# A change to a kernel

A Trainium2 kernel in raw Bass. Each change is traced through the code before it is run; then its result is given, and at the end why.

## The inputs

From the reference program:

~~~python
D_MODEL = 1024
BATCH = 1
SEQ = 512
DEPTH = 1
A_HEADS = 8
A_KV_HEADS = 2
A_HEAD_DIM = 64
WINDOW = 128
BLOCK = 128
N_BUCKETS = 32
MAX_DISTANCE = 128
B_HEADS = 4
B_KEY_DIM = 64
B_VAL_DIM = 128
B_RANK = 16
GATE_TAU = 16.0
CHUNK = 64
N_GROUPS = 4
EXPERTS_PER_GROUP = 8
TOP_K = 2
D_EXPERT = 256
EPS = 1e-6
NEG_INF = -1e30
IN_SPLITS = (
    A_HEADS * A_HEAD_DIM,
    A_KV_HEADS * A_HEAD_DIM,
    A_KV_HEADS * A_HEAD_DIM,
    B_HEADS * B_KEY_DIM,
    B_HEADS * B_KEY_DIM,
    B_HEADS * B_VAL_DIM,
    B_HEADS * B_VAL_DIM,
    B_RANK,
    D_MODEL,
    D_MODEL,
)
IN_WIDTH = sum(IN_SPLITS)
kernel_name = "hybrid_swa_gla_hier_moe_encoder"
_drawn_inputs = setup_inputs
def setup_inputs(seed: int = 0) -> dict:
    key = jax.random.key(seed)
    ks = jax.random.split(key, 22)
    f32 = jnp.float32
    def nrm(k, shape, scale):
        return jax.random.normal(k, shape, f32) * scale
    bk = B_HEADS * B_KEY_DIM
    return {
        "x": nrm(ks[0], (BATCH, SEQ, D_MODEL), 1.0),
        "w_in": nrm(ks[1], (DEPTH, D_MODEL, IN_WIDTH), D_MODEL ** -0.5),
        "rel_bias": nrm(ks[2], (N_BUCKETS, A_HEADS), 0.5),
        "attn_sink": nrm(ks[3], (DEPTH, A_HEADS), 0.5),
        "gla_wr_fwd": nrm(ks[4], (DEPTH, B_RANK, bk), B_RANK ** -0.5),
        "gla_br_fwd": nrm(ks[5], (DEPTH, bk), 0.1),
        "gla_wr_bwd": nrm(ks[6], (DEPTH, B_RANK, bk), B_RANK ** -0.5),
        "gla_br_bwd": nrm(ks[7], (DEPTH, bk), 0.1),
        "gla_norm": 1.0 + nrm(ks[8], (DEPTH, B_VAL_DIM), 0.01),
        "w_branch_a": nrm(ks[9], (DEPTH, A_HEADS * A_HEAD_DIM, D_MODEL), (A_HEADS * A_HEAD_DIM) ** -0.5),
        "w_branch_b": nrm(ks[10], (DEPTH, B_HEADS * B_VAL_DIM, D_MODEL), (B_HEADS * B_VAL_DIM) ** -0.5),
        "w_out": nrm(ks[11], (DEPTH, D_MODEL, D_MODEL), D_MODEL ** -0.5),
        "norm_mix": 1.0 + nrm(ks[12], (DEPTH, D_MODEL), 0.01),
        "norm_ffn": 1.0 + nrm(ks[13], (DEPTH, D_MODEL), 0.01),
        "router_group_w": nrm(ks[14], (DEPTH, D_MODEL, N_GROUPS), D_MODEL ** -0.5),
        "router_group_b": nrm(ks[15], (DEPTH, N_GROUPS), 0.01),
        "router_expert_w": nrm(ks[16], (DEPTH, D_MODEL, N_GROUPS * EXPERTS_PER_GROUP), D_MODEL ** -0.5),
        "router_expert_b": nrm(ks[17], (DEPTH, N_GROUPS * EXPERTS_PER_GROUP), 0.01),
        "expert_w_gate": nrm(ks[18], (DEPTH, N_GROUPS, EXPERTS_PER_GROUP, D_MODEL, D_EXPERT), D_MODEL ** -0.5),
        "expert_w_up": nrm(ks[19], (DEPTH, N_GROUPS, EXPERTS_PER_GROUP, D_MODEL, D_EXPERT), D_MODEL ** -0.5),
        "expert_w_down": nrm(ks[20], (DEPTH, N_GROUPS, EXPERTS_PER_GROUP, D_EXPERT, D_MODEL), D_EXPERT ** -0.5),
        "norm_final": 1.0 + nrm(ks[21], (D_MODEL,), 0.01),
    }
def setup_inputs(seed=0):
    import zlib
    import numpy as np
    out = dict(_drawn_inputs(seed))
    spreads = {}
    factors = {'attn_sink': 28.272,
     'gla_br_bwd': 2.861,
     'gla_norm': 17.917,
     'router_group_b': 44.267,
     'router_expert_b': 14.642,
     'norm_final': 30.056,
     'rel_bias': 2.855,
     'norm_ffn': 4.923}
    for name, (base, spread) in spreads.items():
        noise = np.random.default_rng([zlib.crc32(name.encode()), seed]).standard_normal(out[name].shape)
        drawn = base * np.exp(spread * noise) if base else spread * noise
        out[name] = __import__('jax').numpy.asarray(drawn.astype(out[name].dtype))
    for name, factor in factors.items():
        out[name] = (out[name] * factor).astype(out[name].dtype)
    return out
~~~

## The kernel

This version passes the check below. Parts that the changes do not touch are left out, as marked.

~~~python
import math
from contextlib import ExitStack
import numpy as np
import concourse.bass as bass
from concourse import mybir
F32 = mybir.dt.float32
F32R = mybir.dt.float32r
BF16 = mybir.dt.bfloat16
I32 = mybir.dt.int32
U32 = mybir.dt.uint32
ALU = mybir.AluOpType
ACT = mybir.ActivationFunctionType
AX = mybir.AxisListType.X
P = 128
SEQ = 512
D = 1024
NT = SEQ // P
KC = D // P
# ... lines 19 to 23 left out
GH, GK, GV, RANK = 4, 64, 128, 16
HALF = P // 2
TAU = 16.0
NG, NE = 4, 8
EXPERTS = NG * NE
FE = 256
# ... lines 30 to 35 left out
BG_AT = BV_AT + GH * GV
R_AT = BG_AT + GH * GV
NGRP = 4
GW = TOKW // NGRP
GATE_A, GATE_B = TOK0 + TOKW, TOK0 + TOKW + D
SLOTS = 64
PAIRS = EXPERTS // 2
LAST = PAIRS - 2
# ... lines 44 to 46 left out
CONST = {}
# ... lines 48 to 50 left out
    CONST[_name] = (_at, _at + _w)
    _at += _w
CONST_W = _at
IDENT = CONST["ident"][0]
# ... lines 55 to 89 left out
def hybrid_encoder(nc, x, w_in, rel_bias, attn_sink, wr_f, br_f, wr_b, br_b, gla_norm, w_a, w_b, w_out,
                   norm_mix, norm_ffn, rg_w, rg_b, re_w, re_b, e_gate, e_up, e_down, norm_final,
                   c_mat, c_onehot, c_mask, out):
    hn_dram = nc.dram_tensor("hn_rows", (SEQ, D), F32).ap()
    z_dram = nc.dram_tensor("expert_rows", (2 * SEQ, D), F32).ap()
    v_dram = nc.dram_tensor("bias_by_distance", (HEADS, 512), F32).ap()
    ctx = ExitStack()
    with ctx:
        def sb(name, shape, dt=F32):
            return ctx.enter_context(nc.sbuf_tensor(name, shape, dt))
        def sem(name):
            return ctx.enter_context(nc.semaphore(name))
        def place_at(at, name, width, dt=F32):
            with ExitStack() as gap:
# ... lines 104 to 112 stand in the diff
        gcol = sb("gcol", [P, KC])
        row_norms = sb("row_norms", [P, 6, NT])
        ss, rstd, ss2, rstd2, ss3, rstd3 = (row_norms[:, i_, :] for i_ in range(6))
        softmax = sb("softmax", [P, 4, 2])
        mx, nmx, den, esk = (softmax[:, i_, :] for i_ in range(4))
        dec = sb("dec", [P, GH, 2 * NT])
        between = sb("between", [P, GH, NT - 1])
        oss, ors = sb("oss", [P, NT, GH]), sb("ors", [P, NT, GH])
        half = sb("half", [P, GH])
        lg = sb("lg", [P, NT, NG + EXPERTS])
        rs = sb("rs", [P, 8, NT])
# ... lines 124 to 136 left out
        WSLOT = 2 * (3 * D * FE) // P
        PART = WSLOT // 6
        XH, XL = 0, KC * 512
        YA = XL + KC * 512
# ... lines 141 to 165 left out
        JOBW = KC * GW
# ... lines 167 to 191 left out
        MG = at_
        mg = v3(place_at(at_, "merged", KC * 512), 512)
        at_ += KC * 512
        YB = at_
# ... lines 196 to 224 left out
        unit_base = actf[:, EXPERTS // 2:EXPERTS // 2 + 1].bitcast(BF16)
        turned_lg = place_at(YA + 2 * WSLOT + D, "turned_logits", SEQ)
        BOTH = HALF + NG + EXPERTS
        LT_BANK = {0: 0, 2: 2, 3: 4}
        both_halves = place_at(YA + 2 * WSLOT + D + SEQ, "both_halves", NG + EXPERTS)
        slot01 = place_at(YA, "slots01", 2 * WSLOT)
        slot2a, slot2b = place_at(MG, "slot2a", 2 * PART), place_at(RING2, "slot2b", 5 * PART)
        slot2c, slot2d = place_at(YA + 2 * WSLOT, "slot2c", PART), place_at(XL + 2 * D, "slot2d", PART)
        slot2e = place_at(2 * D, "slot2e", PART)
        assert YA + 2 * WSLOT + PART <= MG
        assert RING2 + 4 * PART >= END_ALL
# ... lines 236 to 245 stand in the diff
                      [(n_, 1), (n_, 2), (n_ + 1, 0)] if n_ + 1 < PAIRS else [(n_, 1), (n_, 2)])
# ... lines 247 to 258 stand in the diff
        xgT = v3(place_at(0, "xgT", D), P)
        y_sb = place_at(D, "y", D)[:, :]
        h_silu, h_sb = place_at(SMALL, "h_silu", FE)[:, :], place_at(SMALL + FE, "h_sb", FE)[:, :]
        hT = v3(place_at(SMALL + 2 * FE, "hT", 2 * P), P)
        zt = place_at(YA + WSLOT, "zt", NT * 2 * D)[:, :].rearrange("p (t w n) -> p t w n", t=NT, w=2)
        gfin = place_at(YA + WSLOT + NT * 2 * D, "gfin", D)[:, :]
        junk3 = place_at(YA + WSLOT + NT * 2 * D + D, "squares3", D)
        ylast = [[place_at(MG + (2 * i_ + j_) * D, f"ylast{i_}{j_}", D, F32R)[:, :] for j_ in range(2)] for i_ in range(2)]
        spare = YA + WSLOT + NT * 2 * D + 2 * D
        owner = v3(place_at(spare, "owner", 2 * SEQ, F32R), SEQ)
        two_rows = place_at(spare + 2 * SEQ, "two_rows", P // 2)[:, :]
        assert spare + 2 * SEQ + P // 2 <= YA + 2 * WSLOT
# ... lines 271 to 275 left out
        TABLE, WEIGHTS = slice(256, 384), slice(384, 512)
# ... lines 277 to 299 left out
        m_in = [[s[f"{m}{k}"] for m in ("gate_in", "up_in", "down_in")] for k in range(4)]
# ... lines 301 to 311 left out
        def job_view(w, J):
            n = {"q": 256, "k": P, "tok": GW}[jobs[J][0]]
            at = (J % 2) * JOBW
# ... lines 315 to 337 left out
        def unit_used(eng, u):
            kind, side, j = units[u]
            if kind == "gate":
                eng.wait_ge(s["gate_done"], KC * side + j + 1)
            elif kind == "branch":
# ... lines 343 to 353 stand in the diff
        block = ctx.enter_context(nc.Block())
        def key_blocks(b):
            return list(range(max(0, b - 1), min(NT, b + 2)))
# ... lines 357 to 359 left out
        TOK_HALVES = {i: k for k, i in enumerate(i for i in range(NI - 1) if i not in QUIET)}
        assert len(TOK_HALVES) == 6 * NT
# ... lines 362 to 364 left out
        FB, TB, SCB = (5, 6), (4, 0), (7, 1)
# ... lines 366 to 376 left out
        def _(sp):
            def small_loads():
                wr_v = wr[0:RANK, :].rearrange("r (h d k) -> r d h k", h=GH, d=2)
                br_v = wr[RANK:RANK + 1, :].rearrange("r (h d k) -> r d h k", h=GH, d=2)
                small = [(wr_v[:, 0], wr_f.rearrange("r (h k) -> r h k", h=GH)),
                         (wr_v[:, 1], wr_b.rearrange("r (h k) -> r h k", h=GH)),
# ... lines 383 to 389 stand in the diff
                         (rb[:, NG:], re_b.partition_broadcast(P))]
                for dst, src in small:
                    sp.dma_start(dst, src).then_inc(s["small_in"], 16)
            for t in range(NT):
                sp.dma_start(x_in[:, t, :], x[t * P:(t + 1) * P, :]).then_inc(s[f"rows_in{t}"], 16)
                if t == 0:
                    sp.dma_start(K["ident"], c_mat[:, IDENT:IDENT + P]).then_inc(s["ident_in"], 16)
            for k in range(2 * len(jobs)):
# ... lines 398 to 400 left out
                if k == RAWS:
# ... lines 402 to 404 left out
                    sp.dma_start(cst[:, IDENT + P:], c_mat[:, IDENT + P:]).then_inc(s["const_in"], 16)
                    sp.dma_start(cst[:, 0:IDENT], c_mat[:, 0:IDENT]).then_inc(s["const_in"], 16)
# ... lines 407 to 413 left out
                else:
                    at = K0 if what[0] == "k" else TOK0 + GW * what[1]
                    n = P if what[0] == "k" else GW
                    sp.dma_start(dst, w_rows[:, cs, at:at + n]).then_inc(raw1_in[k % RAWS], 16)
            def load_unit(u):
# ... lines 419 to 422 left out
                if kind == "gate":
                    at = (GATE_A, GATE_B)[side] + P * j
                    sp.dma_start(dst.rearrange("p (c n) -> p c n", c=KC), w_rows[:, :, at:at + P]).then_inc(to, 16)
# ... lines 426 to 431 left out
                        sp.dma_start(d4[kv * DH:(kv + 1) * DH, :, :], rows.rearrange("(g d) n -> d g n", d=DH)).then_inc(to, 16)
                else:
                    sp.dma_start(dst.rearrange("p (c n) -> p c n", c=4),
# ... lines 435 to 441 stand in the diff
                    for e in range(2):
                        sp.dma_start(ring[EXTRA[2 * m + e]], (g_rows, u_rows, d_rows)[m][:, bass.ds(2 * pair + e, 1), :].rearrange(
                            "p e n -> p (e n)")).then_inc(m_in[1][m], 16)
# ... lines 445 to 451 stand in the diff
            for u in range(2):
                load_unit(u)
            for i in range(ZERO_PIECES):
# ... lines 455 to 458 left out
            load_part(6)
# ... lines 460 to 462 left out
            sp.wait_ge(s["br_done"], KC)
            sp.dma_start(gffn, norm_ffn.partition_broadcast(P)).then_inc(s["gain_in"], 16)
            for u in range(FREE, len(units)):
# ... lines 466 to 481 stand in the diff
            sp.wait_ge(s["lo_done"], HALVES + len(units))
            load_part(18)
            store_rows(0)
# ... lines 485 to 487 left out
            for t in range(2, NT):
                load_part(16 + t - 2)
                store_rows(t)
            sp.wait_ge(s["rl_done"], 4)
            load_part(21)
            sp.wait_ge(s["rl_done"], 6)
            load_part(19)
# ... lines 495 to 500 stand in the diff
                sp.wait_ge(s["g_done"], h + 1)
                for e in range(2):
                    load_half(R + e, h)
# ... lines 504 to 509 stand in the diff
            with sp.If(again > 0):
                used(2, LAST - 1)
                done = sp.alloc_register("sp_pairs_done")
                sp.reg_mov(done, 0)
                with sp.Fori(0, ROUNDS - 1) as r:
                    with sp.Fori(0, PAIRS) as j:
                        act_ = sp.value_load(acti[0:1, bass.ds(PAIRS * r + j, 1)], min_val=0, max_val=1)
                        with sp.If(act_ > 0):
                            n = LAST + sp.snap(done, min_val=0, max_val=P)
                            load_extra(j, lambda m: used(m, n - 1))
                            sp.reg_add(done, done, 1)
            sp.wait_ge(s["moe_done"], 1)
            for t in range(NT):
                rows = z_dram[2 * P * t:2 * P * (t + 1), :].rearrange("(p w) n -> p w n", w=2)
                if t < 2:
                    sp.dma_start(zt[:, t], rows).then_inc(s[f"rows_in{t}"], 16)
                else:
                    rows = z_dram[2 * P * t:2 * P * (t + 1), :].rearrange("(i p) n -> p i n", i=2)
                    sp.dma_start(zt[:, t], rows).then_inc(s[f"rows_in{t}"], 16)
            sp.dma_start(gfin, norm_final.partition_broadcast(P)).then_inc(s["gain_in"], 16)
            for t in range(NT):
                sp.wait_ge(s["f_last"], t + 1)
                sp.dma_start(out[t * P:(t + 1) * P, :], x2[:, t, :]).then_inc(s["out_done"], 16)
            sp.wait_ge(s["out_done"], 16 * NT)
        @block.gpsimd
        def _(pool):
# ... lines 536 to 539 left out
            def inverse_root(dst, sums, n):
                nc.gpsimd.tensor_scalar(dst, sums, 1.0 / n, EPS, ALU.mult, ALU.add).then_inc(s["mean_done"], 1)
# ... lines 542 to 544 left out
            for t in range(NT):
                pool.wait_ge(s["ssA_done"], t + 1)
                inverse_root(rstd[:, t:t + 1], ss[:, t:t + 1], D).then_inc(s["rstd_done"], 1)
# ... lines 548 to 561 left out
            for b in range(NT):
                pool.wait_ge(s["o_sq"], b + 1)
                inverse_root(ors[:, b, :], oss[:, b, :], GV).then_inc(s["rstd_done"], 1)
            for t in range(NT):
                pool.wait_ge(s["ssA_done"], NT + t + 1)
                inverse_root(rstd2[:, t:t + 1], ss2[:, t:t + 1], D).then_inc(s["rstd_done"], 1)
# ... lines 568 to 598 left out
            for n in range(LAST):
                if n + 2 < PAIRS - 1:
                    gather(n + 2, n + 2, n % 2, True)
                else:
                    pool.wait_ge(s["dn_done"], 2 * (LAST - 1))
                    nc.gpsimd.memset(xg_last, 0.0).then_inc(s["xg_zero"], 1)
# ... lines 605 to 607 left out
            for k in range(2):
                pool.wait_ge(s[f"scattered{k}"], 16 * (LAST // 2))
            again = pool.value_load(acti[0:1, (ROUNDS - 1) * PAIRS:(ROUNDS - 1) * PAIRS + 1], min_val=0, max_val=1)
            with pool.If(again > 0):
# ... lines 612 to 615 left out
                with pool.Fori(0, ROUNDS - 1) as r:
                    with pool.Fori(0, PAIRS) as j:
                        act_ = pool.value_load(acti[0:1, bass.ds(PAIRS * r + j, 1)], min_val=0, max_val=1)
                        with pool.If(act_ > 0):
# ... lines 620 to 625 left out
                            pool.wait_ge(s["scattered1"], 16 * dv + 16 * (LAST // 2 + 1))
# ... lines 627 to 636 left out
        def _(pe):
# ... lines 638 to 642 left out
            def product(out_, stat, mov, first, last):
                for q_, (a_, b_) in enumerate(THREE):
                    ins_ = mm(out_, stat[a_], mov[b_], start=first and q_ == 0, stop=last and q_ == 2)
# ... lines 646 to 730 left out
            def gate_or_branch(u, cs=range(KC)):
# ... lines 732 to 737 left out
                if kind == "gate":
# ... lines 739 to 741 left out
                    for c in cs:
                        ws = [w[:, u % 2, c * P:(c + 1) * P] for w in (wh2, wl2)]
                        ins_ = product(bank[FB[j % 2]][:, :], ws, (xh[:, c, :], xl[:, c, :]), c == 0, c == KC - 1)
                    if KC - 1 in cs:
                        ins_.then_inc(s["gate_done"], 1)
                else:
# ... lines 748 to 750 left out
                    for o in (o for o in range(2) if 4 * o in cs):
                        pe.wait_ge(s["sig_done"], KC * side + 2 * j + o + 1)
                        for c in range(4):
                            ws = [w[:, u % 2, c * 256 + o * P:c * 256 + (o + 1) * P] for w in (wh2, wl2)]
                            ins_ = product(bank[FB[o]][:, :], ws, [y_[:, c, :] for y_ in ys], c == 0, c == 3)
                        ins_.then_inc(s["br_done"], 1)
            def turn_r():
                pe.wait_ge(s["mx_done"], NI)
                pe.wait_ge(s["tok_out"], NGRP * NT)
                for b in range(NT):
                    ins_ = tr(bank[0][0:RANK, b * P:(b + 1) * P], tok[:, b, R_AT:R_AT + RANK])
                ins_.then_inc(s["rt_done"], 1)
# ... lines 763 to 781 left out
            def whole_decay(b):
                pe.wait_ge(s["la_done"], NT + 2)
                for h in range(GH):
                    at = (h * NT + b) * 2
                    ins_ = mm(bank[TB[1]][:, at:at + 2], la[:, b, h * P:(h + 1) * P], K["ind"], start=True, stop=True)
                ins_.then_inc(s["dk_done"], 1)
# ... lines 788 to 830 left out
            def outputs(b):
# ... lines 832 to 839 left out
                for h in range(GH):
                    cols = slice(h * GV, (h + 1) * GV)
                    mm(o[:, cols], S_all[:, b, h * P:(h + 1) * P], tok[:, b, BV_AT + h * GV:BV_AT + (h + 1) * GV],
                       start=True, stop=False, skip_group_check=True)
                    ins = mm(o[:, cols], qdT[:, h, b * P:(b + 1) * P], st[:, b, cols], start=False, stop=True,
                             skip_group_check=True)
# ... lines 846 to 909 left out
            def route(t0, t1):
# ... lines 911 to 913 left out
                for c in range(KC):
                    at = (c % 2) * HALF
# ... lines 916 to 947 left out
            for u in range(NT):
                ins = mm(bank[4][0:1, P:P + EXPERTS], onesb[:, 0:1], selb[:, u, :], start=(u == 0), stop=(u == NT - 1),
                         skip_group_check=True)
# ... lines 951 to 953 left out
            for k in range(2 * NT):
                pe.wait_ge(s["hot_done"], k + 1)
                ins = mm(bank[3][:, TABLE][:, 0:PAIRS], hot[:, k, :], by_pair[:, k, :], start=(k == 0), stop=(k == 2 * NT - 1),
                         skip_group_check=True)
            ins.then_inc(s["first_done"], 1)
            keep_busy(17)
            def slot_weights():
                pe.wait_ge(s["hTs_done"], 1)
                pe.wait_ge(s["hot_done"], 2 * NT + 1)
                for k in range(2 * NT):
                    ins_ = mm(bank[3][:, WEIGHTS][:, 0:PAIRS], hot[:, k, :].bitcast(F32), by_weight[:, k, :], start=(k == 0),
                              stop=(k == 2 * NT - 1), skip_group_check=True)
                ins_.then_inc(s["ws_done"], 1)
            def later_tables():
                pe.wait_ge(s["hot_done"], 6 * NT + 1)
                for k in range(2 * NT):
                    ins_ = mm(bank[3][:, TABLE], hot2[:, k, :], tokens_at[:, k, :], start=(k == 0), stop=(k == 2 * NT - 1),
                              skip_group_check=True)
                ins_.then_inc(s["first_done"], 1)
                pe.wait_ge(s["hot_done"], 8 * NT + 1)
                for k in range(2 * NT):
                    ins_ = mm(bank[3][:, WEIGHTS], hot2[:, k, :].bitcast(F32), weights_at[:, k, :], start=(k == 0),
                              stop=(k == 2 * NT - 1), skip_group_check=True)
                ins_.then_inc(s["ws_done"], 1)
            def turn_x(n, k, loads):
                pe.wait_ge(s[f"gathered{k}"], 16 * loads)
                xv = xg[k].rearrange("p (q c) -> p c q", c=KC)
                for c in range(KC):
                    ins = tr(bank[c // 4][:, (c % 4) * P:(c % 4 + 1) * P], xv[:, c, :])
# ... lines 983 to 989 stand in the diff
                        pe.wait_ge(s["xgt_outA"], n + 1)
                    if m == 0 and c == KC // 2:
# ... lines 992 to 998 stand in the diff
                pe.wait_ge(s["h_done"], n + 1)
                hv = h_sb.rearrange("p (q j) -> p j q", j=2)
                for j in range(2):
# ... lines 1002 to 1008 stand in the diff
                pe.wait_ge(s["y_outD"], n + 1)
                for f in range(2):
# ... lines 1011 to 1017 stand in the diff
            turn_x(0, 0, 1)
            gate_or_up(0, 0, *weights_of(0), halved=True)
            for n in range(LAST):
                gate_or_up(n, 1, *weights_of(n))
                if n + 1 < LAST:
                    turn_x(n + 1, (n + 1) % 2, (n + 1) // 2 + 1)
                turn_h(n)
                if n + 1 < LAST:
# ... lines 1026 to 1047 left out
            def last_turn(i):
                k = (LAST + i) % 2
                pe.wait_ge(s[f"gathered{k}"], 16 * ((LAST + i) // 2 + 1))
                xv = (xg_in, xg_last)[i].rearrange("p (q c) -> p c q", c=KC)
                for c in range(KC):
                    ins = tr(bank[c // 4][:, (c % 4) * P:(c % 4 + 1) * P], xv[:, c, :])
                    if c % 4 == 3:
# ... lines 1055 to 1067 stand in the diff
                pe.wait_ge(s["lh_done"], i + 1)
                hv = h_sb.rearrange("p (q j) -> p j q", j=2)
                for j in range(2):
                    ins = tr(bank[3][:, j * P:(j + 1) * P], hv[:, j, :])
# ... lines 1072 to 1085 stand in the diff
                for q_ in range(2):
                    ins = mm(bank[at][:, :], owner[:, i, tt * P:(tt + 1) * P],
                             ylast[i][q_][:, f * 512:(f + 1) * 512], start=(first and q_ == 0), stop=(q_ == 1), skip_group_check=True)
                return ins
            def rows_to_tokens(tt, f, at):
                for h in range(2):
                    ins = mm(bank[at][h * P // 2:(h + 1) * P // 2, :], two_rows, zt[:, tt, h, f * 512:(f + 1) * 512],
                             start=False, stop=True, skip_group_check=True)
# ... lines 1094 to 1133 left out
        def _(act):
            A = nc.scalar.activation
# ... lines 1136 to 1148 left out
            def split_high(k):
                J = k // 2
# ... lines 1151 to 1155 left out
                for raw, h, _ in half_pieces(k):
                    ins_ = A(h, raw, ACT.Copy)
                ins_.then_inc(s["hi_done"], 1)
# ... lines 1159 to 1225 left out
            def rT_evac():
                act.wait_ge(s["rt_done"], 1)
                act.wait_ge(s["s_zero"], 4)
                for at in (0, 64):
                    A(rT[at:at + RANK, :], bank[0][0:RANK, :], ACT.Copy).then_inc(s["lr_hi"], 1)
            def wr_high():
                act.wait_ge(s["s_zero"], 1)
                for at in (0, 32):
                    A(wr3[at:at + RANK + 1, :], wr, ACT.Copy).then_inc(s["lr_hi"], 1)
# ... lines 1235 to 1284 left out
            def silu_gate():
                act.wait_ge(s["tok_out"], NGRP * NT)
                g_all = tok[:, :, BG_AT:BG_AT + GH * GV]
                A(g_all, g_all, ACT.Silu).then_inc(s["silu_done"], 1)
            def squares(b):
                act.wait_ge(s["o_done"], b + 1)
                for h in range(GH):
                    ins_ = A(la[:, b, h * GV:(h + 1) * GV], bank[TB[b % 2]][:, h * GV:(h + 1) * GV], ACT.Square,
                             accum_out=oss[:, b, h:h + 1])
                ins_.then_inc(s["o_sq"], 1)
# ... lines 1295 to 1333 left out
            def row_squares(t):
                act.wait_ge(s["x2_done"], 2 * (t + 1))
# ... lines 1336 to 1360 left out
            def silu(n):
                act.wait_ge(s["u2_done"], n + 1)
                A(h_silu, bank[2][:, 0:FE], ACT.Silu).then_inc(s["silu2_done"], 1)
            def y_evac(n, k, waits, weight):
                act.wait_ge(s["dn_done"], 2 * n + 1)
                if waits is not None:
# ... lines 1367 to 1396 left out
            def last_x(i):
                act.wait_ge(s["lx_done"], 2 * i + 1)
                A(xgT[:, 0:4, :], bank[0][:, :].rearrange("p (c n) -> p c n", c=4), ACT.Copy).then_inc(s["lx_out"], 1)
            def last_silu(i):
                act.wait_ge(s["lu_last"], i + 1)
                A(h_silu, bank[2][:, 0:FE], ACT.Silu).then_inc(s["lsilu_done"], 1)
# ... lines 1403 to 1413 left out
            for t in range(NT):
# ... lines 1415 to 1421 left out
                A(rstd3[:, t:t + 1], ss3[:, t:t + 1], ACT.Copy, scale=1.0 / D, bias=EPS).then_inc(s["ssA_done"], 1)
        @block.vector
        def _(dve):
# ... lines 1425 to 1434 left out
            def scaled(t):
                dve.wait_ge(s["rstd_done"], t + 1)
                V.tensor_scalar(x_in[:, t, :], x_in[:, t, :], rstd[:, t:t + 1], None, ALU.mult).then_inc(s["xn_done"], 1)
            for t in range(NT):
                scaled(t)
            def split_low(k):
                dve.wait_ge(s["hi_done"], k + 1)
                for raw, h, l in half_pieces(k):
                    ins_ = V.tensor_tensor(l, raw, h.bitcast(F32), ALU.subtract)
                ins_.then_inc(s["lo_done"], 1)
            split_low(0)
            dve.wait_ge(s["gcol_done"], 1)
            for c in range(KC):
# ... lines 1448 to 1450 left out
                V.scalar_tensor_tensor(out=xl[:, c, :], in0=bank[c][:, :], scalar=gcol[:, c:c + 1],
                                       in1=xh[:, c, :].bitcast(F32), op0=ALU.mult, op1=ALU.subtract).then_inc(s["xl_done"], 1)
# ... lines 1453 to 1480 left out
            V.tensor_copy(beforeb[:], K["before"]).then_inc(s["cb_done"], 1)
# ... lines 1482 to 1484 left out
            def maxima(i):
                b, h = items[i]
                kb = key_blocks(b)
                n, at = P * len(kb), P * (kb[0] - b + 1)
# ... lines 1489 to 1499 left out
                V.tensor_scalar(nmx[:, i % 2:i % 2 + 1], mx[:, i % 2:i % 2 + 1], -1.0, None, ALU.mult).then_inc(s["nmx_done"], 1)
            def normalise(i):
# ... lines 1502 to 1506 left out
                V.tensor_scalar(p_sb[:, j, 0:n], p_sb[:, j, 0:n], den[:, j:j + 1], None, ALU.mult).then_inc(s["norm_done"], 1)
# ... lines 1508 to 1511 left out
            def split_low_piece(k, part):
# ... lines 1513 to 1515 left out
                for raw, h, l in half_pieces(k):
                    ins_ = V.tensor_tensor(l[:, cs], raw[:, cs], h[:, cs].bitcast(F32), ALU.subtract)
                if part == 1:
                    ins_.then_inc(s["lo_done"], 1)
# ... lines 1520 to 1578 left out
            def u_evac(b):
# ... lines 1580 to 1582 left out
                for rows, n in ((slice(0, GK), b + 1), (slice(GK, P), b - 1)):
                    if 0 <= n < NT:
                        ins_ = V.tensor_tensor(st[rows, n, :].rearrange("p (h n) -> p h n", h=GH),
                                               bank[2 + b % 2][rows, :].rearrange("p (h n) -> p h n", h=GH),
                                               bc(between[rows, :, min(b, n)], GV), ALU.mult)
                ins_.then_inc(s["u_out"], 1)
                dve.wait_ge(s["u_out"], b + 1)
            def state_forward(k):
                for h in range(GH):
                    cols = slice(h * GV, (h + 1) * GV)
                    ins_ = V.scalar_tensor_tensor(out=st[0:GK, k + 1, cols], in0=st[0:GK, k, cols],
# ... lines 1594 to 1596 left out
            def state_backward(n):
                for h in range(GH):
                    cols = slice(h * GV, (h + 1) * GV)
                    ins_ = V.scalar_tensor_tensor(out=st[GK:P, n - 1, cols], in0=st[GK:P, n, cols],
                                                  scalar=between[GK:P, h, n - 1:n], in1=st[GK:P, n - 1, cols],
                                                  op0=ALU.mult, op1=ALU.add)
                link(ins_)
                if n == 1:
                    dve.sem_inc(s["st_done"], 1)
            def gate_weights():
# ... lines 1607 to 1613 stand in the diff
            def normed_gla(b):
                dve.wait_ge(s["rstd_done"], NT + b + 1)
                if b >= 2:
                    dve.wait_ge(s["yt_done"], b - 1)
                for h in range(GH):
                    cols = slice(h * GV, (h + 1) * GV)
                    ins_ = V.scalar_tensor_tensor(out=e12[:, b % 2, cols], in0=bank[TB[b % 2]][:, cols],
                                                  scalar=ors[:, b, h:h + 1], in1=tok[:, b, BG_AT + h * GV:BG_AT + (h + 1) * GV],
                                                  op0=ALU.mult, op1=ALU.mult)
                ins_.then_inc(s["yt_in"], 1)
# ... lines 1624 to 1627 left out
            def merge(side, jj):
                for j in (2 * jj, 2 * jj + 1):
# ... lines 1630 to 1633 left out
                    V.tensor_tensor(gated, gated, bank[FB[j % 2]][:, :], ALU.mult).then_inc(s["mul_done"], 1)
# ... lines 1635 to 1675 left out
            def residual(t):
                if t == 0:
                    dve.wait_ge(s["res_in"], 16 * NT)
                for n in range(2):
                    k = 2 * t + n
                    dve.wait_ge(s["wo_done"], k + 1)
                    cols = slice(n * 512, (n + 1) * 512)
                    V.tensor_tensor(x2[:, t, cols] if t < NT - 1 else bank[k][:, :], x2[:, t, cols], bank[k][:, :], ALU.add
                                    ).then_inc(s["x2_done"], 1)
            def normed(t):
# ... lines 1686 to 1688 left out
                V.scalar_tensor_tensor(out=hn_st[:, t, :], in0=rows_of(t), scalar=rstd2[:, t:t + 1], in1=gffn,
                                       op0=ALU.mult, op1=ALU.mult).then_inc(s["hn_done"], 1)
# ... lines 1691 to 1744 left out
            V.tensor_tensor(shifted, g_lg, bc(gmax, NG), ALU.subtract).then_inc(s["rexp_in"], 1)
# ... lines 1746 to 1796 left out
            def later_tables():
                later = slice(PAIRS, P)
# ... lines 1799 to 1805 left out
                for k in range(2 * NT):
                    V.tensor_scalar(tokens_at[:, k, :], K["iota"], pf[:, 1, k:k + 1], K["tokval"][:, k:k + 1],
                                    ALU.is_equal, ALU.mult).then_inc(s["hot_done"], 1)
                dve.wait_ge(s["first_done"], 2)
                V.tensor_scalar(ztab[:, later], bank[3][:, TABLE][:, later], float(NOWHERE), None, ALU.add).then_inc(s["tabs_done"], 1)
                dve.wait_ge(s["tabs_done"], 2)
                V.tensor_scalar(gtab[:, later], ztab[:, later], 1, None, ALU.logical_shift_right).then_inc(s["tabs_done"], 1)
                for k in range(2 * NT):
                    V.tensor_scalar(weights_at[:, k, :], K["iota"], pf[:, 1, k:k + 1],
                                    wts[:, k // NT, k % NT:k % NT + 1], ALU.is_equal, ALU.mult).then_inc(s["hot_done"], 1)
                dve.wait_ge(s["ws_done"], 2)
                V.tensor_copy(wtab[:, later], bank[3][:, WEIGHTS][:, later]).then_inc(s["ws_out"], 1)
# ... lines 1818 to 1821 left out
            def hidden(n):
                dve.wait_ge(s["silu2_done"], n + 1)
                V.tensor_tensor(h_sb, h_silu, bank[2][:, FE:2 * FE], ALU.mult).then_inc(s["h_done"], 1)
# ... lines 1825 to 1827 left out
            def y_evac(n, k, waits, weight):
                dve.wait_ge(s["dn_done"], 2 * n + 2)
                if waits is not None:
                    dve.wait_ge(s[f"scattered{k}"], 16 * waits)
                V.tensor_scalar(y_sb[:, 512:1024], bank[5][:, :], weight, None, ALU.mult).then_inc(s["y_outD"], 1)
# ... lines 1833 to 1853 left out
            V.tensor_tensor(by_weight, by_weight, bc(wts[:].rearrange("p w t -> p (w t)"), PAIRS), ALU.mult).then_inc(s["hot_done"], 1)
# ... lines 1855 to 1884 left out
            def last_x(i):
                dve.wait_ge(s["lx_done"], 2 * i + 2)
# ... lines 1887 to 1891 left out
            def last_hidden(i):
                dve.wait_ge(s["lsilu_done"], i + 1)
                V.tensor_tensor(h_sb, h_silu, bank[2][:, FE:2 * FE], ALU.mult).then_inc(s["lh_done"], 1)
# ... lines 1895 to 1897 left out
            def last_low(i, f):
                dve.wait_ge(s["ly_hi"], 2 * i + f + 1)
                cols = slice(f * 512, (f + 1) * 512)
                V.scalar_tensor_tensor(out=ylast[i][1][:, cols], in0=bank[4 + f][:, :], scalar=wtab[:, LAST + i:LAST + i + 1],
                                       in1=ylast[i][0][:, cols].bitcast(F32), op0=ALU.mult, op1=ALU.subtract).then_inc(s["ly_lo"], 1)
            def accumulate(n, t, f, at):
                cols = slice(f * 512, (f + 1) * 512)
                dve.wait_ge(s["comb_done"], n)
                V.tensor_tensor(x2[:, t, cols], x2[:, t, cols], bank[at][:, :], ALU.add).then_inc(s["f_acc"], 1)
# ... lines 1907 to 1933 left out
            def final_norm(t):
                dve.wait_ge(s["rstd_done"], 3 * NT + t + 1)
                V.scalar_tensor_tensor(out=x2[:, t, :], in0=rows_of(t), scalar=rstd3[:, t:t + 1], in1=gfin,
                                       op0=ALU.mult, op1=ALU.mult).then_inc(s["f_last"], 1)
# ... lines 1938 to 1970 left out
~~~

## The check

Each version is built for the chip and then run in the instruction-level simulator with its race detector on. The run must end, and the outputs must be finite and agree with the reference within bounds. A version can fail by a data race, a semaphore race, a deadlock, NaN or inf, wrong values, a read of memory that it has not written, or a refusal by the build. The simulator fills memory that was never written with NaN and refuses most reads of bytes that still belong to an earlier tile. The race detector takes semaphore waits and drains, with what follows from them, as order. Queue order serves between TensorE's matmuls and transposes, except in the row-tile case below; on another engine it does not order a compute instruction's write after an earlier compute instruction's read, whatever the distance. It also counts as data races, when nothing orders them, two engines on one PSUM bank and 32-partition quadrant, reads included; two matmuls from different row tiles of one tiling mode into one bank and quadrant; and two Pool instructions in which different Q7 cores both read or both write the same 16 partitions, the cores being counted from each operand's start partition. A wait on an engine's compute instruction covers its earlier compute instructions. Most reads of SBUF or PSUM bytes last written under another tensor's name are refused, padding included.

## Change 1, to the kernel above

~~~diff
--- before.py
+++ after.py
@@ -104,9 +104,11 @@
                 if at:
                     gap.enter_context(nc.sbuf_tensor(f"below_{name}", [P, at], F32))
                 return gap.enter_context(nc.sbuf_tensor(name, [P, width], dt))
-        rw = sb("rw", [P, KC, NG + EXPERTS])
-        gn = sb("gn", [P, GV])
-        cst = sb("cst", [P, CONST_W])
+        GN_AT = KC * (NG + EXPERTS)
+        CST_AT = GN_AT + GV
+        fixed = sb("fixed", [P, CST_AT + CONST_W])
+        rw = fixed[:, 0:GN_AT].rearrange("p (c n) -> p c n", c=KC)
+        gn, cst = fixed[:, GN_AT:CST_AT], fixed[:, CST_AT:]
         K = {n: cst[:, a:b] for n, (a, b) in CONST.items()}
         rb = sb("rb", [P, NG + EXPERTS])
         sink = sb("sink", [P, HEADS])
@@ -236,10 +238,12 @@
         nil_rows = place_at(RING2 + 4 * PART, "nil_rows", D)[:, :]
         part0, part1 = ([slot01[:, (k_ + i_) * PART:(k_ + i_ + 1) * PART] for i_ in range(6)] for k_ in (0, 6))
         behind = [slot2b[:, i_ * PART:(i_ + 1) * PART] for i_ in range(5)]
-        ring = (part0 + [behind[4], behind[3]] + part1 + [slot2a[:, i_ * PART:(i_ + 1) * PART] for i_ in range(2)]
-                + behind[0:3] + [slot2c[:, :], slot2d[:, :], slot2e[:, :]])
+        split = (fixed[:, 0:PART // 2], place_at(YB + 3 * D, "slot2f", PART // 2)[:, :])
+        assert PART // 2 <= CST_AT + CONST["before"][1] and PART // 2 <= CST_AT + IDENT and PART // 2 == D
+        ring = (part0 + [behind[4]] + part1 + [slot2a[:, i_ * PART:(i_ + 1) * PART] for i_ in range(2)]
+                + [behind[3]] + behind[0:3] + [slot2c[:, :], slot2d[:, :], slot2e[:, :], split])
         R = len(ring)
-        EXTRA = (8, 9, 10, 11, 16, 17)
+        EXTRA = (7, 8, 9, 10, 4, 5)
         turns = [(0, 0)]
         for n_ in range(PAIRS):
             turns += ([(n_, 1), (n_ + 1, 0), (n_, 2)] if n_ + 1 < LAST else
@@ -247,12 +251,13 @@
         order = [(n_, m_, e_) for n_, m_ in turns for e_ in range(2)]
         place_of = {w_: i_ % R for i_, w_ in enumerate(order)}
         at_the_end = {place_of[w_] for w_ in order[6 * LAST:]}
-        assert len(place_of) == 6 * PAIRS and not at_the_end & (set(EXTRA) | set(range(8, 16)))
+        assert len(place_of) == 6 * PAIRS and not at_the_end & (set(EXTRA) | set(range(7, 15)))
         assert all(n_ >= LAST for n_, _, _ in order[6 * LAST:])
         HALVED = range(R, R + 2)
         ZERO_PIECES = 2 * NT
-        arrived = {(n_, m_): sum(32 if q_ in HALVED else 16 for q_, (p_, w_, _) in enumerate(order)
+        arrived = {(n_, m_): sum(32 if q_ in HALVED or ring[q_ % R] is split else 16 for q_, (p_, w_, _) in enumerate(order)
                                  if w_ == m_ and p_ % 4 == n_ % 4 and p_ <= n_) for n_ in range(PAIRS) for m_ in range(3)}
+        assert all(arrived[LAST - 1, m_] == 128 for m_ in range(3)) and (LAST - 1) % 4 == 1
         xg_in, xg_extra, xg_last = (place_at(a_, n_, D)[:, :] for a_, n_ in
                                     ((XL + D, "xg"), (MG, "xg_extra"), (YA + WSLOT + NT * 2 * D + D, "xg_last")))
         xg = [xg_in, xg_in, xg_extra]
@@ -343,11 +348,13 @@
                 eng.wait_ge(s["br_done"], KC * side + 2 * j + 2)
             else:
                 eng.wait_ge(s["out_used"], j + 1)
-        def slot_views(n):
-            own = [ring[EXTRA[i] if n is None else place_of[n, i // 2, i % 2]] for i in range(6)]
-            gu = [[own[2 * m + e].rearrange("p (c n) -> p c n", c=KC) for e in range(2)] for m in range(2)]
-            dn = [own[4 + e].rearrange("p (j n) -> p j n", j=2) for e in range(2)]
-            return gu, dn
+        def weights(n, m, e, a, b):
+            at = ring[EXTRA[2 * m + e] if n is None else place_of[n, m, e]]
+            if at is not split:
+                return at[:, a:b]
+            return at[a // D][:, a % D:a % D + b - a]
+        def down_rows(n, e, j, f):
+            return weights(n, 2, e, j * D + f * 512, j * D + (f + 1) * 512)
         g_rows = e_gate.rearrange("e (p c) n -> p e (c n)", p=P)
         u_rows = e_up.rearrange("e (p c) n -> p e (c n)", p=P)
         d_rows = e_down.rearrange("e (p j) n -> p e (j n)", p=P)
@@ -383,7 +390,7 @@
                          (br_v[:, 0], br_f.rearrange("(a h k) -> a h k", a=1, h=GH)),
                          (br_v[:, 1], br_b.rearrange("(a h k) -> a h k", a=1, h=GH)),
                          (sink[:], attn_sink.partition_broadcast(P)),
-                         (gn[:], gla_norm.partition_broadcast(P)),
+                         (gn, gla_norm.partition_broadcast(P)),
                          (rw[:, :, 0:NG], rg_w.rearrange("(c p) n -> p c n", p=P)),
                          (rw[:, :, NG:], re_w.rearrange("(c p) n -> p c n", p=P)),
                          (rb[:, 0:NG], rg_b.partition_broadcast(P)),
@@ -435,7 +442,11 @@
                                  w_b.rearrange("(k p) n -> p k n", p=P)[:, :, 256 * j:256 * (j + 1)]).then_inc(to, 16)
             def load_part(q):
                 pair, m, e = order[q]
-                sp.dma_start(ring[q % R], (g_rows, u_rows, d_rows)[m][:, 2 * pair + e, :]).then_inc(m_in[pair % 4][m], 16)
+                if ring[q % R] is split:
+                    load_half(q, 0)
+                    load_half(q, 1)
+                else:
+                    sp.dma_start(ring[q % R], (g_rows, u_rows, d_rows)[m][:, 2 * pair + e, :]).then_inc(m_in[pair % 4][m], 16)
             def load_extra(pair, waits):
                 for m in range(3):
                     waits(m)
@@ -445,7 +456,7 @@
             def load_half(q, h):
                 pair, m, e = order[q]
                 cols = slice(h * PART // 2, (h + 1) * PART // 2)
-                sp.dma_start(ring[q % R][:, cols], (g_rows, u_rows, d_rows)[m][:, 2 * pair + e, cols]).then_inc(m_in[pair % 4][m], 16)
+                sp.dma_start(split[h] if ring[q % R] is split else ring[q % R][:, cols], (g_rows, u_rows, d_rows)[m][:, 2 * pair + e, cols]).then_inc(m_in[pair % 4][m], 16)
             sp.wait_ge(s["lo_done"], 2 * len(jobs))
             sp.wait_ge(s["xg_zero"], 1)
             FREE = 18
@@ -466,16 +477,16 @@
                 load_unit(u)
                 k = u - FREE
                 if k < 12:
-                    load_part(k if k < 6 else 2 + k)
+                    load_part(k if k < 6 else 1 + k)
                 if k == 8:
                     sp.wait_ge(s["br_done"], 2 * KC)
                 if k >= 12:
                     sp.wait_ge(s["ml_done"], KC)
-                    load_part(2 + k)
+                    load_part(1 + k)
                 if 8 <= k < 8 + NT:
                     sp.dma_start(x2[:, k - 8, :], x[(k - 8) * P:(k - 7) * P, :]).then_inc(s["res_in"], 16)
             sp.wait_ge(s["merged"], KC)
-            load_part(7)
+            load_part(15)
             def store_rows(t):
                 sp.wait_ge(s["hn_done"], t + 1)
                 sp.dma_start(hn_dram[t * P:(t + 1) * P, :], hn_st[:, t, :]).then_inc(s["hn_out"], 16)
@@ -495,6 +506,8 @@
             sp.wait_ge(s["hn_out"], 16 * (ZERO_PIECES + NT))
             sp.wait_ge(s["hT_done"], 2 * NT)
             load_part(20)
+            sp.wait_ge(s["x2_done"], 2 * NT)
+            load_part(22)
             def used(m, n):
                 sp.wait_ge(s[("g_done", "u2_done", "dn_done")[m]], (n + 2, n + 1, 2 * (n + 1))[m])
             for h in range(2):
@@ -504,6 +517,8 @@
             for q in range(R + 2, 6 * PAIRS):
                 n, m, _ = order[q - R]
                 used(m, n)
+                if order[q] == (LAST - 1, 2, 0):
+                    used(2, LAST - 1 - 4)
                 load_part(q)
             sp.wait_ge(s["act_done"], 1)
             again = sp.value_load(acti[0:1, (ROUNDS - 1) * PAIRS:(ROUNDS - 1) * PAIRS + 1], min_val=0, max_val=1)
@@ -983,7 +998,6 @@
                     if c % 4 == 3:
                         ins.then_inc(s["xt_done"], 1)
             def gate_or_up(n, m, own, k, loads, halved=False):
-                gu, _ = slot_views(own)
                 pe.wait_ge(m_in[k][m], loads(m))
                 for c in range(KC):
                     if m == 0 and c == 0:
@@ -992,7 +1006,7 @@
                         pe.wait_ge(s["xgt_outD"], n + 1)
                     for e in range(2):
                         ins = mm(bank[2][e * SLOTS:(e + 1) * SLOTS, m * FE:(m + 1) * FE], xgT[:, c, e * SLOTS:(e + 1) * SLOTS],
-                                 gu[m][e][:, c], start=(c == 0), stop=(c == KC - 1), skip_group_check=True)
+                                 weights(own, m, e, c * FE, (c + 1) * FE), start=(c == 0), stop=(c == KC - 1), skip_group_check=True)
                     if c == KC - 1 or (halved and c == KC // 2 - 1):
                         ins.then_inc(s[("g_done", "u2_done")[m]], 1)
             def turn_h(n):
@@ -1002,7 +1016,6 @@
                     ins = tr(bank[3][:, j * P:(j + 1) * P], hv[:, j, :])
                 ins.then_inc(s["ht_done"], 1)
             def down(n, own, k, loads):
-                _, dn = slot_views(own)
                 pe.wait_ge(s["hTs_done"], n + 1)
                 pe.wait_ge(m_in[k][2], loads(2))
                 pe.wait_ge(s["y_outA"], n + 1)
@@ -1011,7 +1024,7 @@
                     for j in range(2):
                         for e in range(2):
                             ins = mm(bank[4 + f][e * SLOTS:(e + 1) * SLOTS, :], hT[:, j, e * SLOTS:(e + 1) * SLOTS],
-                                     dn[e][:, j, f * 512:(f + 1) * 512], start=(j == 0), stop=(j == 1), skip_group_check=True)
+                                     down_rows(own, e, j, f), start=(j == 0), stop=(j == 1), skip_group_check=True)
                     ins.then_inc(s["dn_done"], 1)
             def weights_of(n):
                 return n, n % 4, lambda m: arrived[n, m]
@@ -1055,13 +1068,12 @@
                         ins.then_inc(s["lx_done"], 1)
             def last_gate_up(i, m):
                 own, k, loads = weights_of(LAST + i)
-                gu, _ = slot_views(own)
                 pe.wait_ge(s["lx_out"], 2 * (i + 1))
                 pe.wait_ge(m_in[k][m], loads(m))
                 for c in range(KC):
                     for e in range(2):
                         ins = mm(bank[2][e * SLOTS:(e + 1) * SLOTS, m * FE:(m + 1) * FE], xgT[:, c, e * SLOTS:(e + 1) * SLOTS],
-                                 gu[m][e][:, c], start=(c == 0), stop=(c == KC - 1), skip_group_check=True)
+                                 weights(own, m, e, c * FE, (c + 1) * FE), start=(c == 0), stop=(c == KC - 1), skip_group_check=True)
                 if m == 1:
                     ins.then_inc(s["lu_last"], 1)
             def last_turn_h(i):
@@ -1072,14 +1084,13 @@
                 ins.then_inc(s["lht_done"], 1)
             def last_down(i):
                 own, k, loads = weights_of(LAST + i)
-                _, dn = slot_views(own)
                 pe.wait_ge(s["lhT_done"], i + 1)
                 pe.wait_ge(m_in[k][2], loads(2))
                 for f in range(2):
                     for j in range(2):
                         for e in range(2):
                             ins = mm(bank[4 + f][e * SLOTS:(e + 1) * SLOTS, :], hT[:, j, e * SLOTS:(e + 1) * SLOTS],
-                                     dn[e][:, j, f * 512:(f + 1) * 512], start=(j == 0), stop=(j == 1), skip_group_check=True)
+                                     down_rows(own, e, j, f), start=(j == 0), stop=(j == 1), skip_group_check=True)
                     ins.then_inc(s["ldn_done"], 1)
             def to_tokens(i, f, tt, at, first):
                 pe.wait_ge(s["ly_lo"], 2 * i + f + 1)
@@ -1607,7 +1618,7 @@
                 dve.wait_ge(s["silu_done"], 1)
                 for b in range(NT):
                     g_all = tok[:, b, BG_AT:BG_AT + GH * GV].rearrange("p (h n) -> p h n", h=GH)
-                    ins_ = V.tensor_tensor(g_all, g_all, gn[:].unsqueeze(1).to_broadcast([P, GH, GV]), ALU.mult)
+                    ins_ = V.tensor_tensor(g_all, g_all, gn.unsqueeze(1).to_broadcast([P, GH, GV]), ALU.mult)
                 link(ins_)
                 V.tensor_tensor(both_halves[:, :], K["ident"][:, 0:NG + EXPERTS], K["ident"][:, HALF:BOTH], ALU.add
                                 ).then_inc(s["cb_done"], 1)
~~~

### Trace

1. Hunks in order.
   - `rw`, `gn` and `cst` become views of one tensor, `fixed`.
   - The ring goes from 22 to 23 places. `behind[3]` moves from 7 to 15, `part1` from 8..13 to 7..12, `slot2a` from 14, 15 to 13, 14. Place 22 is the new two-piece `split` (`fixed[:, 0:D]` and `slot2f` at `YB + 3 * D`). `EXTRA` becomes (7, 8, 9, 10, 4, 5).
   - The asserts and `arrived` follow.
   - `slot_views` becomes `weights` and `down_rows`.
   - The small load of `gn` loses its `[:]`.
   - `load_part` and `load_half` treat `split`.
   - SP's early loads are renumbered, with `load_part(15)` after `merged`.
   - `load_part(22)` follows a wait on `x2_done`.
   - One added `used(2, LAST - 1 - 4)`.
   - PE operands go through the new helpers; DVE's `gn` loses its `[:]`.

2. Sizes. `WSLOT` = 2·3·1024·256/128 = 12288, `PART` = 2048, `PART // 2` = 1024 = `D`. `GN_AT` = 8·36 = 288 and `CST_AT` = 416, so `split[0]` covers `rw`, `gn` and 608 columns of `cst`. The assert puts `IDENT` at 608 or more, so the identity survives. `fixed` has the same width as the three old tensors, and `slot2f` is a placed view, so space need not be summed.

3. Views. With `at` = `split`, `weights(n, m, e, c*256, (c+1)*256)` picks piece `c*256 // 1024` and offset `c*256 % 1024`. For c=3 that is piece 0, 768:1024; for c=4, piece 1, 0:256. `down_rows` with j=1, f=1 gives a=1536, piece 1, 512:1024. No slice crosses a piece, and the shapes equal the old ones ([P,256] and [P,512]). This closes.

4. Is `fixed[:, 0:1024]` still needed when part 22 lands? SP has passed `rl_done` 6, after which `load_part(19)` already overwrites `turned_lg` and `both_halves`, both inside `slot2c` (offsets 1024 to 1572 of 2048). Their use comes after the router products, so `rw` should be finished. `gn` is read in `gate_weights`, ahead of the gated rows and hence of `x2_done`. The order of the constants in the first 608 columns is left out; `K["before"]` is copied to `beforeb` early. What lay at `YB + 3 * D` is left out too. Neither gives a printed fault.

5. Semaphore totals. Turn 0 is (0,0); for n below 13 the turns 1+3n, 2+3n, 3+3n are (n,1), (n+1,0), (n,2). `split` serves q = 22, 45, 68, 91, which are turns 11, 22, 34, 45: (4,0), (7,1), (11,1), (15,0). None has a pair with remainder 1 by 4, and neither do the halved q = 23 (pair 4) and 24 (pair 3). So pairs 1, 5, 9, 13 bring 8·16 = 128 for each m, and the assert holds. Split loads add 32, matching two DMAs of 16.

6. The end assert. `order[84:]` takes places 84 mod 23 = 15..22 and then 0..3. `EXTRA` = {4,5,7,8,9,10} and 7..14 do not meet them. The assert passes at build. It speaks only of pairs 14 and 15, however, so the last loads for earlier pairs must be checked against the buffers laid over `part1`.

7. Which place lies under `xg_last`? It starts at `YA + WSLOT + NT * 2 * D + D`, which is `YA + WSLOT + 9216` and 1024 wide. `part1[i]` starts at `YA + (6 + i) * PART`, which is `YA + WSLOT + 2048·i`. 9216 = 4·2048 + 1024, so `xg_last` is the upper half of `part1[4]`. In the new ring that is place 7 + 4 = 11.

8. Who uses place 11 last? q = 11, 34, 57, 80. q = 80 is turn 40 = 1 + 3·13, which is (13, 1) with e = 0: the up weights of pair 13. Before the change the place was 12 with R = 22, used at 12, 34, 56, 78. q = 78 is turn 39 = (12, 2), the down weights of pair 12.

9. What guards the write of `xg_last`? In the Pool loop `for n in range(LAST)`, n = 0..12 gives `n + 2 < 15` and gathers. n = 13 takes `pool.wait_ge(s["dn_done"], 2 * (LAST - 1))` and then `nc.gpsimd.memset(xg_last, 0.0)`. The count is 26, reached by the down products of pair 12. That covered q = 78 under the old ring.

10. Does 26 cover q = 80 now? PE in trip n = 12 runs the up products of 12, turns x of 13, turns h, the gate products of 13, then `down` of 12, which raises `dn_done` to 26. Only in trip n = 13 does it issue `gate_or_up(13, 1, ...)`, reading `weights(13, 1, 0, c*256, (c+1)*256)`. For c = 4..7 these are columns 1024..2047 of place 11, exactly the columns of `xg_last`. The memset may start as soon as `dn_done` is 26, while PE is only beginning those reads.

11. Might another wait order them? The wait and the memset are adjacent in print. Pool's earlier work concerns gathers up to row set 14 and scatters up to pair 12; a scatter of pair 12 needs its evacuated y, which needs nothing of PE later than the products of pair 12. Pair 13's scatter stands after the memset in that trip. PE's up products of 13 wait on `m_in[1][1]` and the x evacuation, not on a memset. Nothing orders the reads after or before the write.

12. The DMA for q = 80 also meets it. SP waits `used(1, 9)`, which is `u2_done` 10, then loads place 11. Its completion is awaited by PE only in trip 13, so the memset has no order with that DMA's write either. `used(2, LAST - 1 - 4)` applies at q = 82 alone and asks for `dn_done` 20, so it does not help.

13. Neighbours: `owner` begins at `YA + WSLOT + 10240`, with `two_rows` behind it, in `part1[5]`, now place 12, whose last load q = 81 is (13,1,1), formerly (12,2,1). Their writers are left out, so this stays open. The `zt` loads wait for `moe_done` and are late enough.

14. Weighing. The views, counts and build asserts hold. The overwritten constants are unproven but show no fault. The Pool memset of `xg_last` against PE's read of pair 13's up weights, and against their DMA, has no ordering path on any schedule. Zeros could also damage the values of pair 13, but the race detector reports the pair of accesses first. The forecast is a data race in SBUF.

Verdict before the run: it fails with a data race (chance of passing: 4 in 100).

### Result

The version failed with a semaphore race.

~~~text
SemaphoreRace: SP (I-368) increments semaphore 219:down_in2 from 96 to 112 and is not ordered after PE (I-3666)'s wait for it >= 96, which can be met by SP (I-322) (incremented it to 80), SP (I-324) (incremented it to 96) and also by SP (I-324) (incremented it to 96) and this update: on hardware the wait may pass after either.
~~~

## Trying a fix

`down_in2` counts the down weights of pairs 2, 6, 10 and 14. PE waits for 96 in `down(10)`; I-322 and I-324 load pair 10, and I-368 is the first load of pair 14, q = 88. With `R` = 23 it waits only for order[65], (11, 0): `g_done` 13. PE raises that before `down(10)`, so the increment follows neither the wait nor its counted increments. With 22 places it was order[66], (10, 2). The same slip stands at q = 94, pair 15. The added `used(2, LAST - 1 - 4)` cures pair 13 alone; all three need it. Steps 7 to 12 also hold: the `xg_last` memset meets q = 80. Putting `part1[4]` and `part1[5]` at places 7 and 8 ends their use with pair 13's gate, before `down(12)`, and also guards `owner`.

~~~diff
--- before.py
+++ after.py
@@ -241,8 +241,8 @@
         split = (fixed[:, 0:PART // 2], place_at(YB + 3 * D, "slot2f", PART // 2)[:, :])
         assert PART // 2 <= CST_AT + CONST["before"][1] and PART // 2 <= CST_AT + IDENT and PART // 2 == D
-        ring = (part0 + [behind[4]] + part1 + [slot2a[:, i_ * PART:(i_ + 1) * PART] for i_ in range(2)]
+        ring = (part0 + [behind[4]] + part1[4:] + part1[:4] + [slot2a[:, i_ * PART:(i_ + 1) * PART] for i_ in range(2)]
                 + [behind[3]] + behind[0:3] + [slot2c[:, :], slot2d[:, :], slot2e[:, :], split])
         R = len(ring)
-        EXTRA = (7, 8, 9, 10, 4, 5)
+        EXTRA = (9, 10, 11, 12, 4, 5)
         turns = [(0, 0)]
         for n_ in range(PAIRS):
@@ -478,5 +478,5 @@
                 k = u - FREE
                 if k < 12:
-                    load_part(k if k < 6 else 1 + k)
+                    load_part(k if k < 6 else (9, 10, 11, 12, 7, 8)[k - 6])
                 if k == 8:
                     sp.wait_ge(s["br_done"], 2 * KC)
@@ -518,6 +518,6 @@
                 n, m, _ = order[q - R]
                 used(m, n)
-                if order[q] == (LAST - 1, 2, 0):
-                    used(2, LAST - 1 - 4)
+                if order[q] in [(p_, 2, 0) for p_ in range(LAST - 1, PAIRS)]:
+                    used(2, order[q][0] - 4)
                 load_part(q)
             sp.wait_ge(s["act_done"], 1)
~~~

SP now waits for `dn_done` 20, 22 and 24 before the down loads of pairs 13, 14 and 15. Those counts need only loads already issued, so no deadlock arises. The last loads under `xg_last` and `owner` become q = 76 and 77, whose reads precede `dn_done` 26. The first loads keep their memory order, and `EXTRA` keeps its memory. Semaphore totals and space stay equal. What remains is a clash at `split` or another left-out overlay late in the run. Chance of passing: 80 in 100.

The patched version passed the check.

The run confirms that both mends together pass the check; neither was tested alone, and the patched version was not run on a chip. The patch cures the fault: each load follows the wait it could have met. The loads q = 88 and 94 now wait for `down(10)` and `down(11)`, as they did with 22 places. "also guards `owner`" is a guess, since its writers are left out. The end assert still keeps only the loads of pairs 14 and 15 off the places of `part1`; it does not check the last loads of earlier pairs against the tiles laid over them.

## Why change 1 failed

The deciding rule is that an increment must be ordered after a wait that it could also meet, or after the increments which that wait counted. Before the change, reuse after 22 places gave `used(2, 10)`, `dn_done` 22, ahead of pair 14's down load. The Trainium skill's DMA page says that loads in flight sharing a semaphore can fill each other's counts, so a chip could start `down(10)` on unlanded weights.

The trace in hindsight. Step 5 counted only totals, and step 12 dismissed the added wait: "`used(2, LAST - 1 - 4)` applies at q = 82 alone". Neither asked why pair 13 needed it. Computing `order[q - 23]` for q = 88 and 94, beside PE's order of gate n + 1 before `down(n)`, would have shown the same gap for pairs 14 and 15.

Steps 7 to 12 named a second fault that the printed lines support. The message does not name that pair. In the patched version `part1[4]`, under `xg_last`, is place 7, last loaded at q = 76 with (13, 0, 0), whose use `dn_done` 26 covers. Step 14's claim that the detector reports that pair first was unsupported and false.

To carry over. When the length of a load ring changes, recompute for every load on a shared semaphore which wait its reuse distance gives, and compare it with the previous user's wait on that semaphore, especially where the load order changes near the end. A special wait added for one item calls for testing the items after it.
